# A change to a kernel

A Trainium2 kernel in Tile. Each change is traced through the code before it is run; then its result is given, and at the end why.

## The inputs

From the reference program:

~~~python
D_MODEL = 1024
BATCH = 1
SEQ = 512
DEPTH = 2
CHUNK = 64
N_MIXERS = 2
N_SB_LAYERS = (DEPTH + 1) // 2
N_RG_LAYERS = DEPTH // 2
SB_HEADS = 16
SB_HEAD_DIM = D_MODEL // SB_HEADS
Q_BLOCK = 128
RG_WIDTH = D_MODEL
RG_BLOCKS = 16
RG_BLOCK_DIM = RG_WIDTH // RG_BLOCKS
RG_CONV = 4
RG_C = 8.0
D_FF = 4 * D_MODEL
EPS = 1e-6
kernel_name = 'hybrid_stickbreak_rglru_encoder'
_drawn_inputs = setup_inputs
def setup_inputs(seed: int = 0) -> dict:
    key = jax.random.key(seed)
    ks = jax.random.split(key, 20)
    f32 = jnp.float32
    res_scale = (2.0 * DEPTH) ** -0.5
    x = jax.random.normal(ks[0], (BATCH, SEQ, D_MODEL), f32)
    norm_mix = 1.0 + 0.02 * jax.random.normal(ks[1], (DEPTH, D_MODEL), f32)
    norm_mlp = 1.0 + 0.02 * jax.random.normal(ks[2], (DEPTH, D_MODEL), f32)
    mlp_w1 = jax.random.normal(ks[3], (DEPTH, D_MODEL, D_FF), f32) * D_MODEL ** -0.5
    mlp_w2 = jax.random.normal(ks[4], (DEPTH, D_FF, D_MODEL), f32) * (D_FF ** -0.5 * res_scale)
    sb_w_qkv = jax.random.normal(ks[5], (N_SB_LAYERS, D_MODEL, 3 * D_MODEL), f32) * D_MODEL ** -0.5
    sb_w_o = jax.random.normal(ks[6], (N_SB_LAYERS, D_MODEL, D_MODEL), f32) * (D_MODEL ** -0.5 * res_scale)
    rg_w_in = jax.random.normal(ks[7], (N_RG_LAYERS, D_MODEL, 2 * RG_WIDTH), f32) * D_MODEL ** -0.5
    rg_conv_w = jax.random.normal(ks[8], (N_RG_LAYERS, RG_CONV, RG_WIDTH), f32) * RG_CONV ** -0.5
    rg_conv_b = 0.01 * jax.random.normal(ks[9], (N_RG_LAYERS, RG_WIDTH), f32)
    rg_w_a = jax.random.normal(ks[10], (N_RG_LAYERS, RG_BLOCKS, RG_BLOCK_DIM, RG_BLOCK_DIM), f32) * RG_BLOCK_DIM ** -0.5
    rg_b_a = 0.01 * jax.random.normal(ks[11], (N_RG_LAYERS, RG_WIDTH), f32)
    rg_w_x = jax.random.normal(ks[12], (N_RG_LAYERS, RG_BLOCKS, RG_BLOCK_DIM, RG_BLOCK_DIM), f32) * RG_BLOCK_DIM ** -0.5
    rg_b_x = 0.01 * jax.random.normal(ks[13], (N_RG_LAYERS, RG_WIDTH), f32)
    u = jax.random.uniform(ks[14], (N_RG_LAYERS, RG_WIDTH), f32, 0.9, 0.999)
    s = u ** (1.0 / RG_C)
    rg_lambda = jnp.log(s) - jnp.log1p(-s)
    rg_w_o = jax.random.normal(ks[15], (N_RG_LAYERS, RG_WIDTH, D_MODEL), f32) * (RG_WIDTH ** -0.5 * res_scale)
    norm_final = 1.0 + 0.02 * jax.random.normal(ks[16], (D_MODEL,), f32)
    return {'x': x, 'norm_mix': norm_mix, 'norm_mlp': norm_mlp, 'mlp_w1': mlp_w1, 'mlp_w2': mlp_w2,
            'sb_w_qkv': sb_w_qkv, 'sb_w_o': sb_w_o, 'rg_w_in': rg_w_in, 'rg_conv_w': rg_conv_w,
            'rg_conv_b': rg_conv_b, 'rg_w_a': rg_w_a, 'rg_b_a': rg_b_a, 'rg_w_x': rg_w_x,
            'rg_b_x': rg_b_x, 'rg_lambda': rg_lambda, 'rg_w_o': rg_w_o, 'norm_final': norm_final}
def setup_inputs(seed=0):
    import zlib
    import numpy as np
    out = dict(_drawn_inputs(seed))
    spreads = {}
    factors = {'norm_mix': 4.687,
     'norm_mlp': 3.514,
     'rg_conv_b': 13.136,
     'rg_b_a': 64.0,
     'rg_b_x': 51.19,
     'norm_final': 8.1}
    for name, (base, spread) in spreads.items():
        noise = np.random.default_rng([zlib.crc32(name.encode()), seed]).standard_normal(out[name].shape)
        drawn = base * np.exp(spread * noise) if base else spread * noise
        out[name] = __import__('jax').numpy.asarray(drawn.astype(out[name].dtype))
    for name, factor in factors.items():
        out[name] = (out[name] * factor).astype(out[name].dtype)
    return out
~~~

## The kernel

This version passes the check below. Parts that the changes do not touch are left out, as marked.

~~~python
from contextlib import ExitStack, nullcontext
from itertools import chain, count, islice
import numpy as np
import concourse.bass as bass
import concourse.tile as tile
from concourse import mybir
from concourse.masks import make_identity
from concourse._compat import with_exitstack
F32 = mybir.dt.float32
F32R = mybir.dt.float32r
AF = mybir.ActivationFunctionType
ALU = mybir.AluOpType
PSUM = bass.MemoryType.PSUM
P = 128
S = 512
D = 1024
C = D // P
DFF = 4096
H = 16
HD = 64
EPS = 1e-6
RG_C = 8.0
SCALE = HD ** -0.5
ASIDE, FRONT = 16, 64
START = [
# ... lines 26 to 29 left out
WARM = 10
CUT = 2
PACE = 23.7
SCORE0, SCORES = 12, 19
VAL0, VALS = 35, 21
HOLD = 3
LESS = 4
SUMS = 6
BROAD = 10
ORDER = """
# ... lines 40 to 48 left out
EARLY = 5
@with_exitstack
def hybrid_encoder(
    ctx: ExitStack,
    tc: tile.TileContext,
    xT: bass.AP,
    cols: bass.AP,
    w_qk: bass.AP,
    w_v: bass.AP,
# ... lines 58 to 66 left out
):
    nc = tc.nc
    V, A, G, PE = nc.vector, nc.scalar, nc.gpsimd, nc.tensor
    const = ctx.enter_context(tc.tile_pool(name="const", bufs=1))
    wpool = ctx.enter_context(tc.tile_pool(name="wpool", bufs=4))
    work = ctx.enter_context(tc.tile_pool(name="work", bufs=2))
    psum = ctx.enter_context(tc.tile_pool(name="psum", bufs=2, space=PSUM))
    TAGS = ("acc", "acc", "t", "t", "o", "o")
    turn = [0]
    def bank(tag=None):
        if tag is None:
            tag = TAGS[turn[0] % len(TAGS)]
            turn[0] += 1
        return psum.tile([P, S], F32, tag=tag, name=f"ps_{tag}")
    def f(ap):
        return ap.bitcast(F32)
    colt = const.tile([P, cols.shape[1]], F32, tag="colt", name="colt")
    def col(name):
        o, n = COLS[name]
        return colt[:, o : o + n]
    ones = const.tile([P, P], F32, tag="ones", name="ones")
    V.memset(ones, 1.0)
    ident = const.tile([P, P], F32, tag="ident", name="ident")
    make_identity(nc, ident)
    eps_t = const.tile([P, 1], F32, tag="eps", name="eps_t")
    V.memset(eps_t, EPS)
    x_t = const.tile([P, 2 * C * S + 3 * FRONT], F32R, tag="xg", name="xg")
    class Chunks:
        def __init__(self, i):
            self.start, self.down = FRONT + i * (C * S + 2 * FRONT), (0, 0)
        def __getitem__(self, at):
            p, c, cols = at
            a = self.start + c * S - self.down[bool(c or cols.start)]
            return x_t[p, a : a + S][:, cols]
    xgh, xgl = Chunks(0), Chunks(1)
    def x_down(*down):
        xgh.down = xgl.down = down
    bh = const.tile([P, C, S], F32R, tag="bh", name="bh")
    bl = const.tile([P, C, S], F32R, tag="bl", name="bl")
    def halves(gname, c, xc):
        g = col(gname)[:, c : c + 1]
        A.activation(xgh[:, c, :], xc, AF.Identity, scale=g)
        return V.scalar_tensor_tensor(
            xgl[:, c, :], xc, g, f(xgh[:, c, :]), ALU.mult, ALU.subtract
        )
    def inv_rms(ps):
        r = work.tile([P, S], F32, tag="r", name="r")
        A.activation(r, ps, AF.Sqrt, bias=eps_t, scale=1.0 / D)
        V.reciprocal(r, r)
        return r
    class Squares:
        def __init__(self):
            self.acc = work.tile([P, S], F32, tag="ssq", name="ssq", bufs=1)
            self.begun = False
        def chunk(self, c, xc, last=None, pool=None, e=V):
            if not self.begun:
                self.begun = True
                A.activation(self.acc, xc, AF.Square)
            else:
                sq = (pool or work).tile([P, S], F32, tag="sq", name="sq")
                A.activation(sq, xc, AF.Square)
                with tc.issue_after(last.ins) if last else nullcontext():
                    self.last = e.tensor_tensor(self.acc, self.acc, sq, ALU.add)
        def inv_rms(self):
            ps = bank("z")
            PE.matmul(ps, ones, self.acc, start=True, stop=True)
            return inv_rms(ps)
        def inv_squares(self, ps):
            for t in range(S // P):
                PE.matmul(
                    ps[:, t : t + 1], self.acc[:, t * P : (t + 1) * P], ones[:, 0:1],
                    start=True, stop=True,
                )
            n = S // P
            rr = work.tile([P, 2 * n], F32, tag="rr", name="rr", bufs=1)
            V.tensor_scalar(rr[:, :n], ps[:, :n], 1.0 / D, EPS, ALU.mult, ALU.add)
            V.reciprocal(rr[:, :n], rr[:, :n])
            V.tensor_scalar(rr[:, n:], rr[:, :n], -1.0, None, ALU.mult)
            return rr
    def slab_parts(src, cuts):
        raw = wpool.tile([P, C, P], F32, tag="raw", name="raw", bufs=3)
        wh = wpool.tile([P, C, P], F32R, tag="wh", name="wh")
        wl = wpool.tile([P, C, P], F32R, tag="wl", name="wl")
        def fetch(i, queue=nc.sync):
            k = slice(*cuts[i : i + 2])
            queue.dma_start(out=raw[:, k, :], in_=src[:, k, :])
        def part(i, high=A.copy, low=True):
            k = slice(*cuts[i : i + 2])
            if high:
                high(wh[:, k, :], raw[:, k, :])
            if high == V.tensor_copy or not low:
                return
            V.tensor_tensor(wl[:, k, :], raw[:, k, :], f(wh[:, k, :]), ALU.subtract)
        return wh, wl, fetch, part
# ... lines 161 to 163 left out
    def slab(src, cut=1, ks=range(C)):
        raws = rawpools[next(loads) % len(rawpools)]
        raw = raws.tile([P, C, P], F32, tag="raw", name="raw", bufs=3 if raws is wpool else 1)
# ... lines 167 to 169 left out
        wh = pool.tile([P, C, P], F32R, tag="wh", name="wh")
        wl = pool.tile([P, C, P], F32R, tag="wl", name="wl")
# ... lines 172 to 177 left out
    def three(ps, ah, al, wh, wl, start, stop):
        PE.matmul(ps, wh, ah, start=start, stop=False)
        PE.matmul(ps, wl, ah, start=False, stop=False)
        PE.matmul(ps, wh, al, start=False, stop=stop)
    def dense(src, ah, al, tag=None, halves=None, ks=range(C), ps=None):
        wh, wl = halves or slab(src, ks=ks)
        ps = bank(tag) if ps is None else ps
        for k in ks:
            three(ps, ah[:, k, :], al[:, k, :], wh[:, k, :], wl[:, k, :], k == ks[0], k == ks[-1])
        return ps
    def beside(ws, ah, al, pss, at, ks=range(C)):
        for i, k in enumerate(ks):
            if i in at:
                at[i]()
            for ps, (wh, wl) in zip(pss, ws):
                three(ps, ah[:, k, :], al[:, k, :], wh[:, k, :], wl[:, k, :], i == 0, i == C - 1)
    ctx.enter_context(tc.manual_schedule(engines={mybir.EngineType.PE}))
    lams = {
        n: const.tile([P, C], F32, tag=f"lam_{n}", name=n)
# ... lines 197 to 224 left out
    NB = S // P
    PAIRS = H // 2
    half = [slice(0, HD), slice(HD, P)]
    so, early = {}, {}
    home = ctx.enter_context(tc.tile_pool(name="home", bufs=1))
    HOMES = (*(("keep", 4),) * 4, *(("w3", 3),) * 3, ("osum", 1))
    def home_tile(tag, n, name):
        return home.tile([P, S], F32, tag=tag, name=name, bufs=n)
    with ExitStack() as actx:
        hp = actx.enter_context(tc.tile_pool(name="hp", bufs=2))
        sp = actx.enter_context(tc.tile_pool(name="sp", bufs=1))
        later = sp.tile([P, S], F32, tag="later", name="later")
# ... lines 237 to 242 left out
        for i in range(3):
            sc = sp.tile([P, S + 1], F32, tag=f"scan{i}", name=f"scan{i}")
# ... lines 245 to 247 left out
        for i in range(2):
            both = []
            for nm in ("h", "l"):
                t = sp.tile([P, 2 * P], F32R, tag=f"last{nm}{i}", name=f"last{nm}{i}")
# ... lines 252 to 256 left out
        def stacked(tag, parts):
            both = []
            for j in range(2):
                t = hp.tile([P, S], F32R, tag=f"{tag}{j}", name=f"{tag}{j}")
                for a, part in zip(half, parts):
                    nc.sync.dma_start(out=f(t[a, :]), in_=f(part[half[j], :]))
                both.append(t)
            return both
        def parted(x, tag):
            xh = hp.tile([P, S], F32R, tag=f"{tag}h", name=f"{tag}h", bufs=1)
            xl = hp.tile([P, S], F32R, tag=f"{tag}l", name=f"{tag}l", bufs=1)
            A.copy(xh, x)
            V.tensor_tensor(xl, x, f(xh), ALU.subtract)
            return xh, xl
        def q_halves(pair, ps):
            q[pair] = stacked("q", parted(ps, "x"))
        def first_halves(pq, pk):
            qh, ql = parted(pq, "x")
            h = hp.tile([P, S], F32R, tag="th", name="th", bufs=3)
            l = hp.tile([P, S], F32R, tag="tl", name="tl", bufs=3)
            A.copy(h, pk)
            V.tensor_tensor(l, pk, f(h), ALU.subtract)
            q[0], kh[0], kl[0] = (
                [hp.tile([P, S], F32R, tag=f"{tag}{j}", name=f"{tag}{j}") for j in range(2)]
                for tag in ("q", "kh", "kl")
            )
            for moves in (((q, 0, qh), (kh, 0, h), (kh, 1, h)), ((q, 1, ql), (kl, 0, l), (kl, 1, l))):
                for j in range(2):
                    for to, i, part in moves:
                        nc.sync.dma_start(out=f(to[0][j][half[i], :]), in_=f(part[half[j], :]))
        def k_halves(pair, ps):
            ks = hp.tile([P, S], F32, tag="ks", name="ks", bufs=1)
            V.tensor_tensor(ks, ps, norm["r"], ALU.mult)
            h, l = parted(ks, "x")
            kh[pair] = stacked("kh", (h, h))
            kl[pair] = stacked("kl", (l, l))
        def xg_step(ps, k, wh, wl):
            three(ps, xgh[:, k, :], xgl[:, k, :], wh[:, k, :], wl[:, k, :], k == 0, k == C - 1)
        def qk_steps(i, pair, then, halves=None, tag="acc"):
            if halves is None:
                with tc.issue_after(norm["copy"].ins):
                    halves = slab(w_qk[i, pair], CUT)
            wh, wl = halves
            ps = bank(tag)
            for k in range(C):
                xg_step(ps, k, wh, wl)
                if k == C - 1:
                    then(pair, ps)
                yield
        warm = bank("z")
        for _ in range(WARM):
            PE.matmul(warm[:, :P], ones, ones, start=True, stop=True)
        x_down(48, 48)
        xcs = [home_tile(tag, n, "x0") for tag, n in HOMES]
        parts = [slab_parts(w_qk[i, 0], (0, 2, 4, 6, 8)) for i in range(2)]
        parts += [slab_parts(w, (0, 4, 8)) for w in (w_qk[0, 1], w_qk[1, 1], w_v[0, 0], w_v[0, 1])]
        first = [bank("acc") for _ in range(2)]
        sums = work.tile([P, S], F32, tag="ssq", name="ssq", bufs=1)
        odd = hp.tile([P, S], F32, tag="ks", name="odd", bufs=1)
        sqs = [sums, odd, *(sc[:, :S] for sc in scans)]
        sqs += [work.tile([P, S], F32, tag=tag, name="sq") for tag in ("sq", "sq", "r")]
        others = {getattr(mybir.EngineType, e) for e in ("Activation", "DVE", "Pool", "SP")}
        with tc.manual_schedule(engines=others):
            for i in range(2):
                for j in range(2):
                    parts[j][2](i, A)
            nc.sync.dma_start(out=colt, in_=cols)
            A.activation(work.tile([P, 1], F32, tag="rt", name="early"), eps_t, AF.Sqrt)
            for c in range(C):
                nc.sync.dma_start(out=xcs[c], in_=xT[:, c, :])
                if c in (3, 5):
                    for j in range(2):
                        parts[j][2](c // 2 + 1)
            for j in range(2, 6):
                for i in range(2):
                    parts[j][2](i)
            parts[0][3](0, V.tensor_copy)
            for kind, c in START:
                if kind == "x":
                    halves("mix0", c, xcs[c])
                elif (kind, c) == ("q", 0):
                    parts[0][3](c, None)
                elif kind != "s":
                    parts["qknm".index(kind)][3](c)
                else:
                    A.activation(sqs[c], xcs[c], AF.Square)
                    for i in {1: (), 2: (1, 2)}.get(c, (c,) * bool(c)):
                        V.tensor_tensor(sums, sums, sqs[i], ALU.add)
            for k in range(C):
                for n, (low, y) in enumerate(((0, xgh), (0, xgl), (1, xgh))):
                    for i in range(2):
                        PE.matmul(
                            first[i], parts[i][low][:, k, :], y[:, k, :], start=k == n == 0,
                            stop=k == C - 1 and n == 2,
                        )
            first_halves(*first)
        def inverse():
            pc = bank("z")
            for t in range(NB):
                PE.matmul(
                    pc[:, t : t + 1], sums[:, t * P : (t + 1) * P], ones[:, 0:1],
                    start=True, stop=True,
                )
            rc, rp, rn = (work.tile([P, NB], F32, tag=n, name=n, bufs=1) for n in ("rc", "rp", "rn"))
            diag = work.tile([P, S], F32, tag="sq", name="diag")
# ... lines 362 to 371 left out
            pr = bank("z")
            PE.matmul(pr, ones, diag, start=True, stop=True)
            r = work.tile([P, S], F32, tag="r", name="r")
            with tc.high_priority():
# ... lines 376 to 378 left out
        def v_steps(m, tags=("acc",) * NB):
# ... lines 380 to 391 left out
            for t in range(NB):
                ts = slice(t * P, (t + 1) * P)
                ps = bank(tags[t])[:, : 2 * P]
                for k in range(C):
                    wh, wl = (u[:, k % 4, :] for u in ws[k // 4])
                    PE.matmul(ps, xgh[:, k, ts], wh, start=k == 0, stop=False)
                    PE.matmul(ps, xgh[:, k, ts], wl, start=False, stop=False)
                    PE.matmul(ps, xgl[:, k, ts], wh, start=False, stop=k == C - 1)
                    if k == C - 1:
                        vt = hp.tile([P, 4, P], F32R, tag=f"v{t}", name=f"v{t}")
# ... lines 402 to 410 left out
        def so_part(c):
            wh, wl = slab(w_so[c], ks=range(EARLY))
            ps = bank("acc")
            for k in range(EARLY):
                three(ps, bh[:, k, :], bl[:, k, :], wh[:, k, :], wl[:, k, :], k == 0, k == EARLY - 1)
                if k == EARLY - 1:
                    early[c] = hp.tile([P, S], F32, tag="early", name="early")
                    A.copy(early[c], ps)
                yield
        def so_steps(c, tag):
            wh, wl = slab(w_so[c], CUT)
            ps = bank(tag)
            so[c] = ps, wh, wl
            for k in range(C - 2):
                three(ps, bh[:, k, :], bl[:, k, :], wh[:, k, :], wl[:, k, :], k == 0, False)
                yield
        def so_more(c, k):
            ps, wh, wl = so[c]
            three(ps, bh[:, k, :], bl[:, k, :], wh[:, k, :], wl[:, k, :], False, k == C - 1)
            yield
        def so_late(c, tag, k0):
            ps = bank(tag)
            so[c] = ps, *late[c]
            for k in range(k0, C - 1):
                wh, wl = late[c]
                three(ps, bh[:, k, :], bl[:, k, :], wh[:, k, :], wl[:, k, :], k == k0, False)
                yield
        class Spread:
            def __init__(self, tiles, k0):
                self.tiles = [t.rearrange("p (k f) -> p k f", f=P) for t in tiles]
                self.k0 = k0
            def __getitem__(self, at):
                k = at[1] - self.k0
                return self.tiles[k // 4][:, k % 4, :]
        def late_slab(c, k0, tags):
            raw = wpool.tile([P, C, P], F32, tag="raw", name="raw", bufs=3)
            nc.sync.dma_start(out=raw[:, k0:, :], in_=w_so[c][:, k0:, :])
            n = (C - k0 + 3) // 4
            tiles = [hp.tile([P, S], F32R, tag=t, name=t) for t in tags]
            for i in range(n):
                a, b = k0 + 4 * i, min(k0 + 4 * i + 4, C)
                h, l = (t[:, : (b - a) * P].rearrange("p (k f) -> p k f", f=P) for t in tiles[i::n])
                A.copy(h, raw[:, a:b, :])
                V.tensor_tensor(l, raw[:, a:b, :], f(h), ALU.subtract)
            late[c] = Spread(tiles[:n], k0), Spread(tiles[n:], k0)
        late, marks = {}, {}
        turns = [0]
        def score_steps(pair):
            for j in range(2):
                for qb in range(NB):
# ... lines 461 to 463 left out
                    z = bank("z")
                    PE.matmul(z[:, :nn], lhsT, kh[pair][j][:, :nn], start=True, stop=False)
                    PE.matmul(z[:, :nn], lhsT, kl[pair][j][:, :nn], start=False, stop=True)
                    keep = home_tile("keep", 4, "keep")
                    pool = home if qb == NB - 1 else hp
                    wt = pool.tile([P, n], F32, tag=f"w{qb}", name=f"w{qb}", bufs=3)
# ... lines 470 to 491 left out
        def low():
            pair, o = lows.pop()
            V.tensor_tensor(bl[:, pair, :], o, f(bh[:, pair, :]), ALU.subtract)
        def value_steps(pair):
            po, ready, left = {}, {}, {}
            o = None
            def turn(j, kb):
# ... lines 499 to 505 left out
                if kb < NB - 1:
                    th = hp.tile([P, S], F32R, tag="th", name="th", bufs=3)
                    tl = hp.tile([P, S], F32R, tag="tl", name="tl", bufs=3)
# ... lines 509 to 517 left out
            def times(j, kb):
# ... lines 519 to 527 left out
                if kb == NB - 1:
                    tmp = hp.tile([HD, S], F32, tag="otmp", name="otmp", bufs=1)
# ... lines 530 to 532 left out
            for i, g in enumerate(order):
                turn(*g)
                yield
                if i == 1:
                    yield
                if i == 2 and lows:
                    with tc.issue_after(left[order[1]].ins):
                        low()
# ... lines 541 to 552 left out
        def qk(pair):
            if pair == 1:
                return [
                    (qk_steps(0, pair, q_halves, parts[2][:2], "t"), C),
                    (qk_steps(1, pair, k_halves, parts[3][:2], "o"), C),
                ]
            return [(qk_steps(1, pair, k_halves), C), (qk_steps(0, pair, q_halves), C)]
        for p in range(1, PAIRS):
            if p > 1 and p % 2 == 0:
                values = v_steps(p // 2)
            fill += qk(p)
# ... lines 564 to 571 left out
        LATE = sum(n for _, n in fill)
# ... lines 573 to 588 left out
        for i in range(n_fill):
# ... lines 590 to 603 left out
            if i == LATE // 2:
                soft.send(marks["keep"])
            while done < len(due) and due[done][0] < i + 1:
                next(chains[due[done][1]][0])
                done += 1
# ... lines 609 to 619 left out
    def add_x(c, ps):
        V.tensor_tensor(x[c], x[c], ps, ALU.add)
    def residual(srcs, gname, begun={}, ready={}):
        for c in range(C):
            add_x(c, begun[c][0] if c in begun else dense(srcs[c], bh, bl, halves=ready.get(c)))
            halves(gname, c, x[c])
    x_down(0, 0)
    residual(w_so, "mlp0", so, so_next)
    NQ = DFF // D
    HS = S // 2
    BLOCKS = 7
    class Ordered:
        def __init__(self, e):
            self.e, self.on, self.prev = e, False, None
        def __getattr__(self, name):
            def do(*args, **kwargs):
                with tc.issue_after(self.prev.ins) if self.prev else nullcontext():
                    ins = getattr(self.e, name)(*args, **kwargs)
                if self.on:
                    self.prev = ins
                return ins
            return do
        def turn(self, on):
            self.on, self.prev = on, None
    class Mlp:
        PRODUCTS = {
            "P1": (0, "b11", None, "X", 0, False),
            "P5": (5, "b11", "b12", "V", 3, False),
            "P6": (3, "b11", "b22", "X", 1, True),
            "P3": (4, "b22", None, "V", 1, False),
            "P7": (6, "b12", "b22", "X", 3, True),
            "P2": (1, "b21", None, "W", 0, False),
            "P4": (2, "b11", "b21", "X", 2, False),
        }
        SOURCES = {"b11": (0, 0), "b12": (0, 1), "b21": (1, 0), "b22": (1, 1)}
        BANKS = "oottaazz"
        def __init__(self, ctx, layer):
            self.layer, self.sq, self.first = layer, Squares(), None
            self.V, self.A = Ordered(V), Ordered(A)
            self.mp = ctx.enter_context(tc.tile_pool(name=f"mlp{layer}", bufs=2))
            self.c = [
                self.mp.tile([P, 2, S], F32, tag=f"c{i}", name=f"c{i}", bufs=1) for i in range(4)
            ]
            self.begun, self.a = set(), {}
            self.turns = count(4 * layer)
            self.blocks = ExitStack()
            self.bp = self.blocks.enter_context(tc.tile_pool(name=f"blocks{layer}", bufs=2))
            self.u, self.lows, self.s3, self.slots = {}, {}, {}, None
            t = self.bp.tile([P, C // 2 * S + ASIDE], F32R, tag="s41", name="s41", bufs=1)
            self.s41 = t[:, : C // 2 * S].rearrange("p (k s) -> p k s", s=S)
        def y(self, t, h):
            return self.c[t // 2 * 2 + h][:, t % 2, :]
        def bank(self):
            tag = self.BANKS[next(self.turns) % 8]
            return bank("acc" if tag == "a" else tag)
        def u_tile(self, p):
            if p:
                self.u[p] = self.u_tile(0)
            elif p not in self.u:
                self.u[p] = self.mp.tile([P, 2, 4, HS], F32, tag="u", name="u", bufs=1)
            return self.u[p]
        def square(self, t):
            self.squares = self.A.activation(t, t, AF.Square)
        def squared(self, c, also=None):
            if self.first is None:
                self.first = [self.bank() for _ in range(2)]
                ws = [slab(w_m1[self.layer, i]) for i in range(2)]
                beside(ws, xgh, xgl, self.first, {})
            if self.first:
                ps = self.first.pop(0)
            else:
                ps = dense(w_m1[self.layer, c], xgh, xgl, ps=self.bank())
            if also:
                also()
# ... lines 694 to 697 left out
        def places(self, p):
            if p not in self.a:
# ... lines 700 to 706 left out
                else:
                    self.a[p] = [
                        self.bp.tile([P, 2, BLOCKS, HS], F32R, tag=t, name=t, bufs=1)
# ... lines 710 to 712 left out
        def split(self, p, i, of, to):
            h, l = (t[:, i, to, :] for t in self.places(p))
            u = self.u[p][:, i, of, :]
            self.A.copy(h, u)
            self.ready = self.V.tensor_tensor(l, u, f(h), ALU.subtract)
        SUMS = (
            (2, 3, 2, ALU.subtract), (3, 0, 3, ALU.subtract), (0, 2, 0, ALU.subtract), (1, 0, 1, ALU.add),
        )
        def sums(self, p, i):
            u = self.u[p]
            for out, x, y, op in self.SUMS:
                self.V.tensor_tensor(u[:, i, out, :], u[:, i, x, :], u[:, i, y, :], op)
        def xa(self, block, k):
            lo, hi = slice(0, HS), slice(HS, S)
            if block in (0, 1, 2):
                c, ts = ((k, lo), (C // 2 + k, lo), (C // 2 + k, hi))[block]
                return xgh[:, c, ts], xgl[:, c, ts]
            if block == 3:
                return self.s2(k), self.lows[k][:, lo]
            if block == 6:
                return xgh[:, k, hi], self.lows[k][:, hi]
            ts = lo if block == 4 else hi
            return self.s41[:, k, ts], self.lows[C // 2 + k][:, ts]
        def s2(self, k):
            if k in self.s3:
                return (bh, bl)[k // 2][:, C - 1, k % 2 * HS : (k % 2 + 1) * HS]
            return xgl[:, k, HS:]
        def sums_of_x(self, k):
            lo, hi = slice(0, HS), slice(HS, S)
# ... lines 742 to 753 left out
        def low(self, c):
            n = len(self.lows)
            if n == 0:
                t = self.mp.tile([P, S], F32R, tag="low", name="low", bufs=1)
            else:
                tag, bufs = HOMES[0] if n % 2 else HOMES[C // 2]
                t = home.tile([P, S], F32R, tag=tag, name="low", bufs=bufs)
            self.lows[c] = t
            return t
        def halves_of_sums(self, k):
            lo, hi = slice(0, HS), slice(HS, S)
            u, v = x[k], x[C // 2 + k]
            if xgh.down[0]:
                s3 = xgh[:, k, hi]
            else:
                if k % 2 == 0:
                    self.pair = work.tile([P, S], F32R, tag="r", name="s3")
# ... lines 771 to 779 left out
        REPLACE = 19, 21, 24, 25
        LOWER = {15: (0, 0), 16: (1, 0), 17: (0, 1), 18: (0, 2), 22: (1, 1), 23: (1, 2)}
        def lower(self, i, part):
            def at(a, n):
                return x_t[:, a : a + n]
            def firsts(a):
                return at(a, 3 * S).rearrange("p (c s) -> p c s", s=S)[:, :, :HS]
            a = (xgh, xgl)[i].start
            if part:
                a += 2 * (part + 1) * S
                self.A.copy(at(a - ASIDE, 2 * S), at(a, 2 * S))
                return
            self.A.copy(at(a - FRONT, HS), at(a, HS))
            self.A.copy(firsts(a + S - ASIDE), firsts(a + S))
        def replace(self):
            k = min(self.s3)
            here = self.s2(k)
            self.A.copy(xgh[:, k, HS:], f(self.s3.pop(k)))
            self.A.copy(self.s2(k), f(here))
        def slots_of(self, p):
            if p == 0:
                u = self.u_tile(p)
                return [u[:, :, j, :] for j in range(4)]
            tags = ("sq", "sq", "r", "r")
            return [
                work.tile([P, S], F32, tag=t, name="u").rearrange("p (i n) -> p i n", i=2) for t in tags
            ]
        def split_slot(self, p, t, to):
            h, l = (a[:, :, to, :] for a in self.places(p))
            self.A.copy(h, t)
            self.V.tensor_tensor(l, t, f(h), ALU.subtract)
        def up(self, name, w, ps, new):
            block = self.PRODUCTS[name][0]
            w = [t.rearrange("p j (k n) -> p (j k) n", n=2 * P) for t in w]
            for i in range(2):
                for k in range(C // 2):
                    h, l = self.xa(block, k)
                    wh, wl = (t[:, k, i * P : (i + 1) * P] for t in w)
                    for n, (m, y) in enumerate(((wh, h), (wl, h), (wh, l))):
                        PE.matmul(
                            ps[:, i * HS : (i + 1) * HS], m, y,
                            start=new and i == k == n == 0,
                            stop=i == 1 and k == C // 2 - 1 and n == 2,
                            skip_group_check=not new,
                        )
        FROM_DOWN = {
# ... lines 826 to 828 left out
        FROM_UP = {
# ... lines 830 to 832 left out
        def units(self, sources, come_from):
            if self.slots is None:
                self.slots = {at: i for i, at in enumerate(come_from)}
            else:
                self.slots = {at: self.slots[old] for at, old in come_from.items()}
            return [{"src": src} for src in sources]
        def load(self, units, *ats):
            for g, tag in ats:
                t = self.bp.tile([P, 2, S], F32, tag=f"b{self.slots[g, tag]}", name=tag, bufs=1)
                nc.sync.dma_start(out=t.rearrange("p j n -> p (j n)"), in_=units[g]["src"](tag))
                units[g][tag] = t
        def from_up(self, q4):
            return self.units(
                [
                    lambda tag, p=p: w_up[self.layer, q4 - 1, p, *self.SOURCES[tag]].rearrange(
                        "p k n -> p (k n)"
                    )
                    for p in range(2)
                ],
                self.FROM_DOWN,
            )
        def from_down(self, q4):
            return self.units(
                [
                    lambda tag, g=g: w_dn[self.layer, q4, g, *self.SOURCES[tag]].rearrange(
                        "p j n -> p (j n)"
                    )
                    for g in range(2)
                ],
                self.FROM_UP,
            )
        def operand(self, raw):
            pool = wpools[next(slabs) % len(wpools)]
            wh = pool.tile([P, C, P], F32R, tag="wh", name="wh")
            wl = pool.tile([P, C, P], F32R, tag="wl", name="wl")
            wh, wl = (t.rearrange("p (j k) f -> p j (k f)", j=2) for t in (wh, wl))
            self.A.copy(wh, raw)
            self.V.tensor_tensor(wl, raw, f(wh), ALU.subtract)
            return wh, wl
        def source(self, unit, name):
            b = self.PRODUCTS[name][1]
            if b == "b21":
                t = wpool.tile([P, C, P], F32, tag="raw", name="raw", bufs=3)
                t = t.rearrange("p (j k) f -> p j (k f)", j=2)
                nc.sync.dma_start(out=t.rearrange("p j n -> p (j n)"), in_=unit["src"](b))
                unit[b] = t
            return unit[b]
        def added(self, unit, name, far=False):
            _, b, to, *_ = self.PRODUCTS[name]
            if far or name in self.FAR:
                G.dma_start(
                    out=unit[b].rearrange("p j n -> p (j n)"), in_=unit["src"](to), accum_op=ALU.add
                )
            elif to:
                self.V.tensor_tensor(unit[b], unit[b], unit[to], ALU.add)
        FAR = "P7", "P4"
        def times(self, name, g, i, w, ps, new, cols=slice(0, S)):
            block = self.PRODUCTS[name][0]
            ts = slice(i * P, (i + 1) * P)
            wh, wl = w
            for jj in range(2):
                h, l = (t[:, jj, block, ts] for t in self.a[g])
                first, last = new and g == jj == 0, g == jj == 1
                for n, (m, y) in enumerate(((h, wh), (h, wl), (l, wh))):
                    PE.matmul(
                        ps, m, y[:, jj, cols], start=first and n == 0,
                        stop=last and n == 2, skip_group_check=not new,
                    )
        def collect(self, name, i, ps, cols=slice(0, S)):
            out, less = self.PRODUCTS[name][4:]
            y = self.c[out][:, i, cols]
            t = NB * less + out // 2 * 2 + i
            scale = self.rr[:, t : t + 1]
            if (out, i) in self.begun:
                self.gained = self.V.scalar_tensor_tensor(y, ps, scale, y, ALU.mult, ALU.add)
            else:
                self.begun.add((out, i))
                A.activation(y, ps, AF.Identity, scale=scale)
        ORDERS = {
# ... lines 912 to 914 left out
        def order(self, kind):
            order = self.ORDERS[kind].split()
            return [(name, int(g)) for name, g in zip(order[::2], order[1::2])]
        def part(self, sums, name, g, w):
            to = self.PRODUCTS[name][3]
            if to not in sums:
                sums[to] = [self.bank() for _ in range(2)]
            for i in range(2):
                self.times(name, g, i, w, sums[to][i], name in ("P1", "P5", "P2"))
        UP = "P1", "P5", "P6", "P3", "P7", "P2", "P4"
        STEPS = 28
        def run(self, first, between, end):
            steps = []
            for q4 in range(NQ):
                kind = "last" if self.layer and q4 == NQ - 1 else "mid"
                if q4:
                    steps += [("up", q4, p, name) for p in range(2) for name in self.UP]
                steps += [("down", q4, g, name) for name, g in self.order(kind)]
            units, ws, sums, us = {("down", 0): first}, {}, {}, {}
            def place(i):
                return (i + self.STEPS // 2) % self.STEPS
            def unit(i):
                kind, q4, g, _ = steps[i]
                return units[kind, q4][g]
            done, made = set(), {}
            FARS = [("P6", 0)]
            def add(i, ahead=1):
                if i >= len(steps) or i in done or steps[i][3] not in ("P5", "P6"):
                    return
                *what, name = steps[i]
                far = what[0] == "down" and (name, what[2]) in FARS
                if ahead > (5 if far else 2 if name == "P5" else what[0] == "up"):
                    return
                if steps.index((*what, {"P5": "P1", "P6": "P5"}[name])) in made:
                    done.add(i)
                    self.added(unit(i), name, far=far)
            def make(i):
                if i >= len(steps):
                    return
                name = steps[i][3]
                ws[i] = made[i] = self.operand(self.source(unit(i), name))
                for before, x in (("P5", "P7"), ("P6", "P4")):
                    if name == before:
                        self.added(unit(i), x)
            def prepare(i):
                if i < len(steps) and steps[i][0] == "up" and steps[i][3] == "P7":
                    return
                if i - 1 in range(len(steps)) and i - 1 not in made and i > 2:
                    make(i - 1)
                if i < len(steps) and steps[i][0] == "down":
                    add(i, 0)
                    if waiting and place(i) in (20, 22, 23):
                        self.split_slot(*waiting.pop(0))
                make(i)
                for n in range(i + 1, i + 6):
                    add(n, n - i)
            def last_sums(u, which):
                for to, a, b, how in which:
                    self.V.tensor_tensor(u[to], u[a], u[b], how)
            def load(i):
# ... lines 975 to 981 left out
                elif at == 4:
                    units["down", q4] = self.from_down(q4)
                    self.load(units["down", q4], (0, "b11"), (0, "b12"), (1, "b11"))
                elif at == 11:
                    self.load(units["down", q4], (1, "b12"), (0, "b22"), (1, "b22"))
                elif at == 14 and q4 == NQ - 1:
                    end.ready()
                elif at == 22 and q4 < NQ - 1:
                    units["up", q4 + 1] = self.from_up(q4 + 1)
                    self.load(units["up", q4 + 1], (0, "b11"), (0, "b12"), (0, "b22"), (1, "b11"))
                elif at == 25 and q4 < NQ - 1:
                    self.load(units["up", q4 + 1], (1, "b12"), (1, "b22"))
            def leave(i):
# ... lines 995 to 998 left out
                bank = sums[kind, q4, p if kind == "up" else 0][self.PRODUCTS[name][3]]
                if kind == "down":
                    if q4 == 0 and self.s3 and place(i) in self.REPLACE:
                        self.replace()
                    apart = p and name == "P2" and self.layer and q4 == NQ - 1
                    if p and not apart:
                        self.collect(name, 0, bank[0])
                    if steps[min(ahead, len(steps) - 1)][0] == "down":
                        add(ahead, 0)
                    if p and not apart:
                        self.collect(name, 1, bank[1])
                    prepare(ahead)
                    if apart:
                        for n in range(2):
                            self.collect(name, n, bank[n])
                    if later and place(i) > 15:
                        later.pop()()
                    if q4 == 0:
                        x_down(FRONT, ASIDE)
                        if place(i) in self.LOWER:
                            self.lower(*self.LOWER[place(i)])
                    return
                u, three = us[p], bank.rearrange("p (i n) -> p i n", i=2)
                keep = {"P1": 0, "P6": 1, "P5": 2, "P7": 3}.get(name)
                if keep is not None:
                    self.A.copy(u[keep], three)
                at, x, y, op = {
# ... lines 1026 to 1033 left out
                    def fourth(u=u, three=three, p=p):
                        self.A.activation(u[3], three, AF.Relu)
                        self.square(u[3])
                        if p:
                            last_sums(u, self.SUMS[:2])
                        else:
                            self.sums(p, slice(0, 2))
# ... lines 1041 to 1047 left out
                if op:
                    def rest(u=u, at=at):
                        self.A.activation(u[at], u[at], AF.Relu)
                        self.square(u[at])
                        if p:
                            self.split_slot(p, u[at], at)
                    if p and name == "P3":
                        later.append(rest)
                    else:
                        rest()
                    if name == "P2" and not p:
                        self.split(p, slice(0, 2), slice(0, 3), slice(0, 3))
                elif name == "P4" and p:
                    last_sums(u, self.SUMS[2:3])
                    self.split_slot(p, u[2], 5)
                    later.append(lambda: last_sums(u, self.SUMS[3:]))
                    waiting[:] = [(p, u[j], 3 + j) for j in (0, 1, 3)]
                elif name in ("P5", "P6") and p:
                    n = ("P5", "P6").index(name)
                    self.split(0, n, slice(0, 4), slice(3, 7))
# ... lines 1068 to 1072 left out
            def beside():
                make(2)
                for e in (self.V, self.A):
                    e.turn(True)
            self.squared(C - 1, beside)
            self.split(1, 1, slice(0, 3), slice(0, 3))
# ... lines 1079 to 1125 left out
    with ExitStack() as mctx:
        mlp = Mlp(mctx, 0)
        dram = mctx.enter_context(tc.tile_pool(name="dram", bufs=1, space=bass.MemoryType.DRAM))
        away = dram.tile([P, C, S], F32, tag="away", name="away")
        squares = Squares()
        last = {}
        def feature(c, tag):
            pt = bank(tag)
            for t in range(NB):
                PE.transpose(
                    pt[:, t * P : (t + 1) * P], mlp.y(t, c // 4)[:, c % 4 * P : (c % 4 + 1) * P],
                    ident,
                )
            add_x(c, pt)
            last["low"] = halves("mix1", c, x[c])
        def end(ws, xs):
            x_down(0, 0)
            for i in range(2):
                for g in range(2):
                    mlp.times("P4", g, i, ws[g], xs[i], False)
                mlp.collect("P4", i, xs[i])
                if i == 0:
                    for c in range(4, C):
                        feature(c, "zzoo"[c - 4])
                        squares.chunk(c, x[c], e=G)
        def between(c):
            for n in {0: (0, 4), 1: (1, 5), 2: (2, 6), 3: (3,), 4: (7,)}.get(c, ()):
                nc.sync.dma_start(out=away[:, n, :], in_=x[n])
            if c == C - 1:
                soft.send(mlp.ready)
        def back():
            for c in range(C):
                x[c] = home_tile(*HOMES[c], "x")
                nc.sync.dma_start(out=x[c], in_=away[:, c, :])
# ... lines 1160 to 1174 left out
        with tc.tile_pool(name="squares", bufs=4) as pool:
# ... lines 1176 to 1178 left out
    wmore = wctx.enter_context(tc.tile_pool(name="wmore", bufs=2))
    with ExitStack() as rctx:
        rp1 = rctx.enter_context(tc.tile_pool(name="rp1", bufs=1))
        rp2 = rctx.enter_context(tc.tile_pool(name="rp2", bufs=2))
        GW = 3
        gates_h, gates_l = (
            rp1.tile([P, GW, 2, P], F32R, tag=t, name=t) for t in ("gh", "gl")
# ... lines 1186 to 1189 left out
        def gate_raw(c0):
            t = work.tile([P, S], F32, tag="sq", name="graw")
            t = t.rearrange("p (c i n) -> p c i n", c=4, i=2)
            G.dma_start(out=t, in_=w_gate[:, c0 : c0 + 4])
            for c in range(4):
                graw[c0 + c] = t[:, c]
        OV, OA = Ordered(V), Ordered(A)
        def gate_blocks(c):
            for j in range(2):
                a = slice(j * HD, (j + 1) * HD)
                yield gates_h[a, c % GW, :, a], gates_l[a, c % GW, :, a], graw[c][a]
        def gate_high(c):
            for wh, _, raw in gate_blocks(c):
                OA.copy(wh, raw)
        def gate_low(c):
            for wh, wl, raw in gate_blocks(c):
                OV.tensor_tensor(wl, raw, f(wh), ALU.subtract)
# ... lines 1207 to 1209 left out
        SLABS = "c2 z0 z1 c3 c4 c5 z2 c6 z3 c7 z4 z5 z6 z7".split()
        ws = {"c2": third}
        raws, fetched, made = {}, count(), count(3)
        def fetch(key):
            i = int(key[1:]) + (C if key[0] == "c" else 0)
            pool = wmore if next(fetched) % 4 == 3 else wpool
            raws[key] = pool.tile([P, C, P], F32, tag="raw", name="raw", bufs=3 if pool is wpool else 1)
            nc.sync.dma_start(out=raws[key], in_=w_ro[i] if key[0] == "o" else w_in[i])
        def weights_high(key):
            pool = wmore if next(made) % 6 > 3 else wpool
            wh = pool.tile([P, C, P], F32R, tag="wh", name="wh")
            wl = pool.tile([P, C, P], F32R, tag="wl", name="wl")
            ws[key] = wh, wl
            OA.copy(wh, raws[key])
        def weights_low(key):
            wh, wl = ws[key]
            OV.tensor_tensor(wl, raws.pop(key), f(wh), ALU.subtract)
        def weights_added(key):
            wh, wl = ws[key]
            OA.activation(wl, f(wh), AF.Copy, scale=-1.0)
            G.dma_start(out=wl, in_=raws.pop(key), accum_op=ALU.add)
        TURNS = ["t", "t", "o", *("acc", "acc", "t", "t") * 3]
        turns = count()
        def product(key):
            tag = TURNS[SLABS.index(key)]
            if key == "c2":
                ps[key] = bank(tag)
                beside([ws.pop(key)], xgh, xgl, [ps[key]], {6: norm})
            else:
                ps[key] = dense(None, xgh, xgl, halves=ws.pop(key), tag=tag)
        def norm():
            ps["norm"] = bank("z")
            PE.matmul(ps["norm"], ones, sq.acc, start=True, stop=True)
        def rms():
            nonlocal r
            r = work.tile([P, S], F32, tag="r", name="r")
            OA.activation(r, ps.pop("norm"), AF.Sqrt, bias=eps_t, scale=1.0 / D)
        def inverse():
            OV.reciprocal(r, r)
        def scaled(c):
            OV.tensor_tensor(ps[f"c{c}"], ps[f"c{c}"], r, ALU.mult)
        def taps_of(c):
            return [cw[:, i * C + c : i * C + c + 1] for i in range(4)]
        def first_tap(c):
            aa[c], xc[c], om[c] = (
                rp1.tile([P, S], F32, tag=t, name=t, bufs=n)
                for t, n in (("aa", 5), ("bt", 6), ("om", C))
            )
            OA.activation(
                xc[c], ps[f"c{c}"], AF.Identity, bias=col("conv_b")[:, c : c + 1],
                scale=taps_of(c)[3],
            )
        def taps(c):
            x0, p = xc[c], ps.pop(f"c{c}")
            for d in range(1, 4):
                OV.scalar_tensor_tensor(
                    x0[:, d:], p[:, : S - d], taps_of(c)[3 - d], x0[:, d:], ALU.mult, ALU.add
                )
        def high(c):
            i = C - 4 + c % 4
            gin[c] = bh[:, i, :], bl[:, i, :]
            OA.copy(gin[c][0], xc[c])
        def low(c):
            OV.tensor_tensor(gin[c][1], xc[c], f(gin[c][0]), ALU.subtract)
        def gates(c):
            xch, xcl = gin[c]
            gh, gl = gates_h[:, c % GW], gates_l[:, c % GW]
            pg[c] = []
            for i in range(2):
                pi = bank("zzoo"[next(turns) % 4])
                PE.matmul(pi, gh[:, i, :], xch, start=True, stop=False)
                PE.matmul(pi, gl[:, i, :], xch, start=False, stop=False)
                PE.matmul(pi, gh[:, i, :], xcl, start=False, stop=True)
                pg[c].append(pi)
        def sigmoids(c):
            for t, p, b in zip((aa, om), pg.pop(c), ("b_a", "b_x")):
                OA.activation(t[c], p, AF.Sigmoid, bias=col(b)[:, c : c + 1])
        def gated_input(c):
            OV.tensor_tensor(xc[c], om[c], xc[c], ALU.mult)
        def tanh(c):
            OA.activation(om[c], aa[c], AF.Tanh, scale=c4[:, c : c + 1])
        def exp(c):
            a0[c] = rp2.tile([P, S], F32, tag="a0", name="a0")
            OA.activation(a0[c], aa[c], AF.Exp, scale=c8[:, c : c + 1])
        def decay(c):
            d = rp2.tile([P, S], F32, tag="d", name="d")
            OV.scalar_tensor_tensor(d, a0[c], 1.0, om[c], ALU.add, ALU.mult)
            G.tensor_scalar(aa[c], d, -1.0, 1.0, ALU.mult, ALU.add)
            OV.scalar_tensor_tensor(xc[c], a0.pop(c), 1.0, xc[c], ALU.add, ALU.mult)
        def root(c):
            OA.activation(om[c], om[c], AF.Sqrt)
        def recur(c):
            OV.tensor_tensor(xc[c], xc[c], om[c], ALU.mult)
            OV.tensor_tensor_scan(om[c], aa[c], xc[c], 0.0, ALU.mult, ALU.add)
        def gate(c):
            z[c] = rp1.tile([P, S], F32, tag="z", name="z", bufs=6)
            OV.tensor_tensor(z[c], ps.pop(f"z{c}"), r, ALU.mult)
        def gelu(c):
            OA.activation(z[c], z[c], AF.Gelu_apprx_tanh)
        def times_gate(c):
            OV.tensor_tensor(z[c], om[c], z[c], ALU.mult)
        def out_high(c):
            OA.copy(bh[:, c, :], z[c])
        def out_low(c):
            OV.tensor_tensor(bl[:, c, :], z[c], f(bh[:, c, :]), ALU.subtract)
        STEPS = {
# ... lines 1316 to 1336 left out
    with ExitStack() as mctx:
        mlp = Mlp(mctx, 1)
        def between(c):
            t = c
            if t not in range(NB):
                return
            for h in range(2):
                pt = mlp.bank()
                for i in range(4):
                    PE.transpose(
                        pt[:, i * P : (i + 1) * P], x[4 * h + i][:, t * P : (t + 1) * P], ident
                    )
                A.copy(mlp.y(t, h), pt)
                mlp.begun.add((t // 2 * 2 + h, t % 2))
        gb = []
        def factors():
            for h in range(2):
                gb.append(home_tile(*HOMES[h], "gb"))
                nc.sync.dma_start(
                    out=gb[h], in_=g_final[:, h * S : (h + 1) * S].broadcast_to([P, S])
                )
# ... lines 1358 to 1361 left out
        EV, EA = Ordered(V), Ordered(A)
        def square(t, h, i, cols=slice(0, S), end=False):
            junk = work.tile([P, S], F32, tag="sq", name="junk")
            EA.activation(
                junk[:, cols], mlp.y(t, h)[:, cols], AF.Square, accum_out=ss[:, t, i : i + 1]
            )
            if not end:
                EA.activation(
                    bias[:, t : t + 1], ss[:, t, i : i + 1], AF.Identity,
                    bias=bias[:, t : t + 1] if i else eps_t, scale=1.0 / D,
                )
        def scaled(t, h, cols=slice(0, S), e=G):
            y = mlp.y(t, h)[:, cols]
            e.tensor_tensor(y, y, gb[h][:, cols], ALU.mult)
        def root(t, i):
            rt = work.tile([P, 1], F32, tag="rt", name="rt")
            EA.activation(rt, ss[:, t, i : i + 1], AF.Sqrt, bias=bias[:, t : t + 1], scale=1.0 / D)
            EV.reciprocal(rt, rt)
            return rt
        def leaves(t, h, queue):
            queue.dma_start(out=out[t * P : (t + 1) * P, h * S : (h + 1) * S], in_=mlp.y(t, h))
        def scaled_half(t, h, rt, queue):
            y = mlp.y(t, h)
            EA.activation(y, y, AF.Copy, scale=rt)
            leaves(t, h, queue)
        def whole_half(t, h, rt, cut=None, last=None):
            y = mlp.y(t, h)
            with tc.issue_after(last.ins) if last else nullcontext():
                EV.scalar_tensor_tensor(
                    y[:, cut:], y[:, cut:], rt, gb[h][:, cut:],
                    ALU.mult, ALU.mult,
                )
            if cut:
                EV.tensor_scalar(y[:, :cut], y[:, :cut], rt, None, ALU.mult)
            leaves(t, h, nc.sync)
# ... lines 1397 to 1434 left out
COLS = {}
# ... lines 1436 to 1442 left out
def _slabs(w):
    k, n = w.shape
    w = w.reshape(k // D, C, P, n // P, P).transpose(0, 3, 2, 1, 4)
    return np.ascontiguousarray(w.reshape(-1, P, C, P))
def _col(v):
    return v.reshape(-1, P).T
def kernel(**inputs):
# ... lines 1450 to 1453 left out
    cols = [
        g["norm_mix"][0], g["norm_mix"][1], g["norm_mlp"][0], g["norm_mlp"][1],
        g["rg_conv_w"][0], g["rg_conv_b"][0], g["rg_b_a"][0], g["rg_b_x"][0], g["rg_lambda"][0],
    ]
# ... lines 1458 to 1482 left out
    args = [
        nc.dram_tensor(f"in_{k}", a.shape, mybir.dt.from_np(a.dtype), kind="ExternalInput").ap()
        for k, a in arrays.items()
    ]
    args.append(nc.dram_tensor("out_0", (S, D), F32, kind="ExternalOutput").ap())
# ... lines 1488 to 1492 left out
~~~

## The check

Each version is built for the chip and then run in the instruction-level simulator with its race detector on. The run must end, and the outputs must be finite and agree with the reference within bounds. A version can fail by a data race, a semaphore race, a deadlock, NaN or inf, wrong values, a read of memory that it has not written, or a refusal by the build. The simulator fills memory that was never written with NaN and refuses most reads of bytes that still belong to an earlier tile. Tile gives a tile its slot at its first write; tiles of one tag take their slots in the order in which the code first writes them, while other ready work may be reordered; a deadlock over slots is found when the kernel is built.

## Change 1, to the kernel above

~~~diff
--- before.py
+++ after.py
@@ -306,7 +306,7 @@
         warm = bank("z")
         for _ in range(WARM):
             PE.matmul(warm[:, :P], ones, ones, start=True, stop=True)
-        x_down(48, 48)
+        x_down(FRONT, 48)
         xcs = [home_tile(tag, n, "x0") for tag, n in HOMES]
         parts = [slab_parts(w_qk[i, 0], (0, 2, 4, 6, 8)) for i in range(2)]
         parts += [slab_parts(w, (0, 4, 8)) for w in (w_qk[0, 1], w_qk[1, 1], w_v[0, 0], w_v[0, 1])]
~~~

### Trace

1. The diff has one hunk. `x_down(48, 48)` becomes `x_down(FRONT, 48)` with `FRONT = 64`, so `xgh.down = xgl.down` changes from (48, 48) to (64, 48). It touches column offsets inside the one tile `x_t` (tag `xg`, width 2·8·512 + 3·64 = 8384 columns). No bank, semaphore, tag or shape changes.

2. How an index becomes an address: `a = self.start + c * S - self.down[bool(c or cols.start)]`, then `x_t[p, a : a + S][:, cols]`. `xgh.start` is 64 and `xgl.start` is 64 + 4096 + 128 = 4288. The first entry of `down` applies only when c is 0 and `cols.start` is None or 0; every other access takes 48. Before the change both entries agreed, so each chunk had one base whatever the slice. After it, chunk 0 has two bases:
 - xgh chunk 0, `:` or a slice starting at 0: base 0.
 - xgh chunk 0, a slice starting above 0: base 16.
 - xgh chunk 1: 16 + 512 = 528; chunk 7: 3600 to 4112.
 - xgl chunk 0: base 4224 or 4240; chunk 1: 4752; chunk 7 ends at 8336.

3. Does any access leave the tile or overlap a neighbouring chunk? The lowest column is 0 and the highest end is 8336, below 8384. xgh ends at 4112, before xgl at 4224. All bounds hold, so neither an out-of-bounds access nor a refusal comes from the new offsets.

4. Writers under this setting: `halves("mix0", c, xcs[c])` runs `A.activation(xgh[:, c, :], ...)` and the subtraction into `xgl[:, c, :]`. The slice is `:`, with start None. For c = 0 the high half lands in columns 0 to 511 and the low half in 4224 to 4735. For c = 1 the high half lands in 528 to 1039 and the low half in 4752 to 5263. Columns 512 to 527 and 4736 to 4751 therefore receive nothing from these writes. In the old layout chunk 0 occupied 16 to 527, contiguous with chunk 1.

5. Readers with a full slice: the first products read `y[:, k, :]`, and `xg_step` reads `xgh[:, k, :]` and `xgl[:, k, :]`. At k = 0 both take base 0 or 4224, which are the bytes written. At k = 1 and k = 7 both sides use 48. The q and k products agree with their writers.

6. Readers with a partial slice: `v_steps` has `ts = slice(t * P, (t + 1) * P)` and `PE.matmul(ps, xgh[:, k, ts], wh, start=k == 0, stop=False)`, with the same slice on `xgl`. For k = 0:
 - t = 0: start 0, base 0, columns 0 to 127. Correct.
 - t = 1: start 128, base 16, columns 144 to 271. The data for tokens 128 to 255 sits in 128 to 255, so the operand is shifted by 16 tokens.
 - t = 3: start 384, base 16, columns 400 to 527. Columns 400 to 511 hold tokens 400 to 511, and columns 512 to 527 are the gap.
 For `xgl` at t = 3 the range is 4624 to 4751, whose last 16 columns are also the gap.

7. Could something else fill the gap before `v_steps`? The printed writers of `x_t` are `halves`, `lower` and `replace`; the last two run in the first MLP, much later. `x_t` is allocated in `const`, and no memset of it is printed. Parts of `v_steps` and the lines around the lambda setup are left out and are not guessed at. The next printed offset change is `x_down(0, 0)` before `residual`, after attention. On the printed lines the gap is unwritten.

8. What the gap does: `xgh[:, 0, ts]` is the stationary operand, and the Trainium skill's TensorE page gives the product as `lhsT.T @ rhs`. Stationary columns 112 to 127 are thus output rows 112 to 127, tokens 496 to 511. The unwritten columns are filled with NaN, so those 16 rows of the t = 3 value bank become NaN, and accumulating k = 1 to 7 keeps them NaN. They then feed `vt` of tag `v3` and the attention values. Separately, t = 1 and t = 2 give finite but shifted contributions.

9. Ordering: does the moved address lose a dependency? The t = 3 read still overlaps chunk 0's write on 400 to 511, so a data dependency remains. No wait or increment was removed, and no race follows.

10. Weighing: the 16-token shift alone would be wrong values. The gap read at t = 3, k = 0 is certain on every schedule and puts NaN into the value product before any output comparison. Reading never-written columns is the cause; since the simulator fills such columns rather than refusing them, NaN on the way is the expected form, with an unwritten-read report next and wrong values behind it.

Verdict before the run: it produces NaN or inf (chance of passing: 3 in 100).

### Result

The version read memory that it had not written, or went out of bounds.

~~~text
RuntimeError: Attempt to read data for sbuf tensor xg_77 (id: 10) accessed memory that's partially uninitialized
~~~

## Trying a fix

Steps 6 to 8 found it: `xg_77` is `x_t`, tag `xg`, and the "partially uninitialized" operand is `v_steps`' chunk 0 at t = 3, columns 400 to 527, with 512 to 527 unwritten. The slices must be cut from the base that `halves` wrote.

~~~diff
--- before.py
+++ after.py
@@ -395,7 +395,7 @@
                 for k in range(C):
                     wh, wl = (u[:, k % 4, :] for u in ws[k // 4])
-                    PE.matmul(ps, xgh[:, k, ts], wh, start=k == 0, stop=False)
-                    PE.matmul(ps, xgh[:, k, ts], wl, start=False, stop=False)
-                    PE.matmul(ps, xgl[:, k, ts], wh, start=False, stop=k == C - 1)
+                    PE.matmul(ps, xgh[:, k, :][:, ts], wh, start=k == 0, stop=False)
+                    PE.matmul(ps, xgh[:, k, :][:, ts], wl, start=False, stop=False)
+                    PE.matmul(ps, xgl[:, k, :][:, ts], wh, start=False, stop=k == C - 1)
                     if k == C - 1:
                         vt = hp.tile([P, 4, P], F32R, tag=f"v{t}", name=f"v{t}")
~~~

`xgh[:, k, :]` has no start, so chunk 0 keeps base 0 (4224 for `xgl`) and t = 3 reads 384 to 511, all written; t = 1 and 2 lose their shift too. Chunks 1 to 7 keep their addresses, and the MLP's use of the two offsets is untouched. No tile or bank is added. The remaining risk is a partial slice of chunk 0 in a left-out attention line, which is unlikely. Chance of passing: 92 in 100.

The patched version passed the check.

The pass confirms step 8's read as the fault: only the three operand lines in `v_steps` changed. The patched version was not run on a chip. The patch cures it: every token slice now starts from the base that `halves` wrote, and the 64/48 offsets, with no order added, stay. Whether the shift at t = 1 and 2 alone would fail was not tested. `__getitem__` still gives chunk 0 two bases, so a slice of chunk 0 that starts above 0 needs the same form in attention; no other printed attention line takes one.

## Why change 1 failed

A partial slice must use the base at which its data was last written, or it reads shifted or unwritten columns; this comes from `down[bool(c or cols.start)]`, and the checker's refusal from the message. In the passing kernel both entries were 48 until `x_down(0, 0)`, so the choice made no difference in attention. A chip would be harmed too: by the code, t = 1 to 3 use chunk 0 shifted by 16 tokens, and t = 3 also 16 stale columns (not run).

The trace in hindsight. The cause was reached, but the stated form was not: step 10 forecast NaN first and placed the unwritten read behind it. Steps 2, 6 and 7 decided the case. Step 10 is false in "the simulator fills such columns rather than refusing them": the partly uninitialized read itself stopped the run. So step 8 is also false in that the 16 rows "become NaN", and step 10 in that the read "puts NaN into the value product": the run ended at the read. The addresses recount correctly. The failing result settles that no left-out line had filled whatever was read, which step 7 had left open; the pass ties that read to `v_steps`. The 16-token shift in steps 6 and 10 was a second fault that no run showed alone; the patched version does not have it, since `[:, k, :][:, ts]` gives all four token slices one base.

To carry over. When an offset depends on the slice asked for, compute the base for both the whole-slice writer and each partial-slice reader, and check that every column read was written and holds the element meant; here a partly uninitialized operand stopped the simulator at the read.
